# A change to a kernel

A Trainium2 kernel in raw Bass. Each change is traced through the code before it is run; then its result is given, and at the end why.

## The inputs

From the reference program:

~~~python
D_MODEL = 1024
BATCH = 1
SEQ = 128
DEPTH = 1
DEC_BATCH = 1
DEC_SEQ = 1024
PAST_LEN = 128
GRID_W = 64
CONV_WIDTH = 1024
HGRN_HEADS = 8
HGRN_DK = 128
HGRN_DV = 128
HGRN_KW = HGRN_HEADS * HGRN_DK
HGRN_VW = HGRN_HEADS * HGRN_DV
CHUNK = 32
N_EXPERTS = 16
EC_CAPACITY_FACTOR = 2
D_EXPERT = 1024
EPS = 1e-6
PROJ_WIDTHS = (CONV_WIDTH, CONV_WIDTH, CONV_WIDTH, HGRN_KW, HGRN_KW, HGRN_KW,
               HGRN_VW, HGRN_VW, D_MODEL, D_MODEL)
PROJ_TOTAL = sum(PROJ_WIDTHS)
kernel_name = "hybrid_diffusion_conv_hgrn2_ec_moe_step"
_drawn_inputs = setup_inputs
def setup_inputs(seed: int = 0) -> dict:
    key = jax.random.key(seed)
    ks = jax.random.split(key, 24)
    n = jax.random.normal
    D = D_MODEL
    return {
        'x_prompt': n(ks[0], (BATCH, SEQ, D), jnp.float32),
        'x_sample': n(ks[1], (DEC_BATCH, DEC_SEQ, D), jnp.float32),
        'state_hgrn': 0.5 * n(ks[2], (DEC_BATCH, DEPTH, 2, HGRN_HEADS, HGRN_DK, HGRN_DV), jnp.float32),
        'c': n(ks[3], (DEC_BATCH, D), jnp.float32),
        'c_ctx': n(ks[4], (D,), jnp.float32),
        'w_ada': 0.5 * D ** -0.5 * n(ks[5], (DEPTH, D, 6 * D), jnp.float32),
        'b_ada': 0.02 * n(ks[6], (DEPTH, 6 * D), jnp.float32),
        'norm1': 1.0 + 0.05 * n(ks[7], (DEPTH, D), jnp.float32),
        'w_in': D ** -0.5 * n(ks[8], (DEPTH, D, PROJ_TOTAL), jnp.float32),
        'conv_w': 0.5 * n(ks[9], (DEPTH, 3, CONV_WIDTH), jnp.float32),
        'conv_b': 0.02 * n(ks[10], (DEPTH, CONV_WIDTH), jnp.float32),
        'hgrn_lb': 0.1 * n(ks[11], (2, DEPTH + 1, HGRN_KW), jnp.float32),
        'hgrn_onorm': 1.0 + 0.05 * n(ks[12], (DEPTH, HGRN_VW), jnp.float32),
        'w_out_a': CONV_WIDTH ** -0.5 * n(ks[13], (DEPTH, CONV_WIDTH, D), jnp.float32),
        'w_out_b': HGRN_VW ** -0.5 * n(ks[14], (DEPTH, HGRN_VW, D), jnp.float32),
        'w_o': D ** -0.5 * n(ks[15], (DEPTH, D, D), jnp.float32),
        'norm2': 1.0 + 0.05 * n(ks[16], (DEPTH, D), jnp.float32),
        'w_router': D ** -0.5 * n(ks[17], (DEPTH, D, N_EXPERTS), jnp.float32),
        'w_e_gate': D ** -0.5 * n(ks[18], (DEPTH, N_EXPERTS, D, D_EXPERT), jnp.float32),
        'w_e_up': D ** -0.5 * n(ks[19], (DEPTH, N_EXPERTS, D, D_EXPERT), jnp.float32),
        'w_e_down': D_EXPERT ** -0.5 * n(ks[20], (DEPTH, N_EXPERTS, D_EXPERT, D), jnp.float32),
        'final_norm': 1.0 + 0.05 * n(ks[21], (D,), jnp.float32),
    }
def setup_inputs(seed=0):
    import zlib
    import numpy as np
    out = dict(_drawn_inputs(seed))
    spreads = {}
    factors = {'state_hgrn': 8.0, 'conv_b': 8.0, 'hgrn_onorm': 8.0, 'norm2': 5.164}
    for name, (base, spread) in spreads.items():
        noise = np.random.default_rng([zlib.crc32(name.encode()), seed]).standard_normal(out[name].shape)
        drawn = base * np.exp(spread * noise) if base else spread * noise
        out[name] = __import__('jax').numpy.asarray(drawn.astype(out[name].dtype))
    for name, factor in factors.items():
        out[name] = (out[name] * factor).astype(out[name].dtype)
    return out
~~~

## The kernel

This version passes the check below. Parts that the changes do not touch are left out, as marked.

~~~python
from contextlib import ExitStack
import numpy as np
import concourse.bass as bass
from concourse import mybir
from concourse.alu_op_type import AluOpType as ALU
ACT = mybir.ActivationFunctionType
AX = mybir.AxisListType
F32 = mybir.dt.float32
F32R = mybir.dt.float32r
U32 = mybir.dt.uint32
BF16 = mybir.dt.bfloat16
ds = bass.ds
P = 128
D = 1024
KT = D // P
# ... lines 16 to 23 left out
GW = 256
NE = 16
CAP_L = 2 * TL * P // NE
CAP_C = 2 * P // NE
# ... lines 28 to 37 left out
def shape_constants():
# ... lines 39 to 47 left out
    c[:, C_END:C_END + P] = np.where(t % 32 < CAP_C, t % 32 + 1, -1)
    c[:, C_END + P] = np.where(np.arange(P) % 32 < CAP_C, np.arange(P) // 32, 4 * T + np.arange(P) // 32 * CAP_C + np.arange(P) % CAP_C)
# ... lines 50 to 54 left out
class Region:
    def __init__(self, nc, start, end):
        self.nc, self.at, self.end = nc, start, end
    def __call__(self, name, shape, dtype=F32):
        size = int(np.prod(shape[1:])) * (2 if dtype == BF16 else 4)
        t = self.nc.alloc_sbuf_tensor_at(name, shape, dtype, offset=self.at)
        self.at += (size + 31) // 32 * 32
        assert self.at <= self.end, (name, self.at, self.end)
        return t
def trunk(nc, x_prompt, x_sample, state, cond, c_ctx, w_ada, b_ada, norm1, w_in, conv_w, conv_b,
# ... lines 65 to 67 left out
    with ctx:
# ... lines 69 to 85 left out
        x1_d = scratch("x1_d", [T + CAP_C, D])
        h2_d = scratch("h2_d", [T + CAP_C, D])
        PS = [ctx.enter_context(nc.psum_tensor(f"bank{i}", [P, 512], F32)) for i in range(8)]
# ... lines 89 to 97 left out
        W_OFF = keep.at
        W = keep("W", [P, 5, 2, KT, P], F32R)
        W_FULL = nc.alloc_sbuf_tensor_at("W_FULL", [P, 5, 2, KT, P], F32, offset=W_OFF)
        HT_OFF = keep.at
        HT = keep("HT", [P, 2, KT, T], F32R)
        HT_FULL = nc.alloc_sbuf_tensor_at("HT_FULL", [P, 2, KT, T], F32, offset=HT_OFF)
        after_h = keep.at
        we_in = [lasting(f"we_in{i}") for i in range(8)]
# ... lines 106 to 113 left out
        SLOT = KT * GW * 4
        WF = nc.alloc_sbuf_tensor_at("WF", [P, 8, 2, D], F32, offset=W_OFF)
        ORDER_W = [(kind, e, kp) for e in range(-1, NE) for kind in "gdu" for kp in range(4)]
        ORDER_W = [(kind, e + (kind != "d"), kp) for kind, e, kp in ORDER_W]
        ORDER_W = [w for w in ORDER_W if 0 <= w[1] < NE]
        WED_OFF = HT_OFF + KT * T * 4
        WED = nc.alloc_sbuf_tensor_at("WED", [P, 4, KT, GW], F32, offset=WED_OFF)
# ... lines 121 to 392 left out
        after_y0 = br.at
# ... lines 394 to 416 left out
        STEPS = F_STEPS + A_STEPS + G_STEPS
# ... lines 418 to 499 left out
        def expert_rows(eng, q):
            kind, e, kp = ORDER_W[q]
            src = w_e_v["dgu".index(kind)][:, e, 2 * kp:2 * kp + 2, :]
            eng.dma_start(WF[:, q % 8], src).then_inc(we_in[q % 8], 16)
# ... lines 504 to 546 left out
        OBL_FULL = nc.alloc_sbuf_tensor_at("OBL_FULL", [P, KT, T], F32, offset=mg.at)
# ... lines 548 to 556 left out
        AM = nc.alloc_sbuf_tensor_at("AM", [P, KT, GW], F32, offset=W_OFF + 4 * SLOT)
        NB = 2 * KT
        def mod_weights(eng, b):
            eng.dma_start(AM[:], w_ada_v[:, :, 2 * D + b * GW:2 * D + (b + 1) * GW]).then_inc(am_in, 16)
# ... lines 561 to 591 left out
        def merge_sync(sp):
# ... lines 593 to 610 left out
                for b in range(4, NB):
# ... lines 612 to 631 left out
                    if b == KT + 3:
                        for slot in range(4):
                            sp.dma_start(WED[:, slot], w_o_v[:, :, slot * GW:(slot + 1) * GW]).then_inc(wo_in, 16)
# ... lines 635 to 808 left out
        with nc.Block() as block:
# ... lines 810 to 874 left out
            def _(pe):
                def product_step(g, j):
                    kind, at = STEPS[j]
# ... lines 878 to 882 left out
                    first = g == 0 and kind == "f"
                    if first:
                        pe.wait_ge(h_hi, 2 * at + 2)
                    if at == 0:
                        pe.wait_ge(w_lo, g * 10 + ("fwv".index(kind) + 1 if kind in "fwv" else split_of(kind)))
                    slot = {"f": 0, "w": 1, "v": 2, "q": 3, "o": 4, "x": 0, "c": 1, "b": 2, "g": 3, "h": 4}[kind]
                    for i, (a, b) in enumerate(PARTS):
                        if first and b == 1:
                            pe.wait_ge(h_lo, 2 * at + 2)
                        for k in range(KT):
                            ins = nc.tensor.matmul(bank[:, 0:CH], W[:, slot, a, k, :],
                                                   HT[:, b, k, at * CH:(at + 1) * CH],
# ... lines 895 to 1179 left out
            def _(dve):
# ... lines 1181 to 1244 left out
                def decayed(g, m, d):
# ... lines 1246 to 1251 left out
                    for level, size in ((QUARTER, 64), (HALF, P)):
                        w = size // 2
                        el, kl, ql = (x.rearrange("p (b w) -> p b w", w=size) for x in (e[:, level], k, q))
                        first, second = (kl, ql) if d == 0 else (ql, kl)
                        nc.vector.tensor_tensor(el[:, :, 0:w], el[:, :, 0:w], first[:, :, 0:w], ALU.mult)
# ... lines 1257 to 1443 left out
        after_tables = mx.at
# ... lines 1445 to 1452 left out
        WOH = nc.alloc_sbuf_tensor_at("WOH", [P, 4, KT, GW], F32R, offset=W_OFF + 4 * SLOT)
        WOL = nc.alloc_sbuf_tensor_at("WOL", [P, 4, KT, GW], F32R, offset=WED_OFF)
        MIXL = nc.alloc_sbuf_tensor_at("MIXL", [P, KT, T], F32R, offset=hi - KT * T * 4)
# ... lines 1456 to 1463 left out
        MH_FULL = nc.alloc_sbuf_tensor_at("MH_FULL", [P, 2, D], F32, offset=mx.at)
        MH = mx("MH", [P, 2, KT, P], F32R)
# ... lines 1466 to 1525 left out
        with nc.Block() as block:
            @block.sync
            def _(sp):
# ... lines 1529 to 1538 left out
                sp.dma_start(x1_d[T:T + CAP_C, :], x_prompt[0, 0:CAP_C, :]).then_inc(spare_in, 16)
                sp.dma_start(h2_d[T:T + CAP_C, :], x_prompt[0, 0:CAP_C, :]).then_inc(spare_in, 16)
# ... lines 1541 to 1583 left out
            def _(pe):
                def mix_part(i, h, first, last):
                    t = ORDER[i]
                    for n in range(first, last):
# ... lines 1588 to 1593 left out
                        lhs = MIXL[:, k, t * P:(t + 1) * P] if b else MH[:, i % 2, k, :]
                        ins = nc.tensor.matmul(PS[2 * (i % 2) + h][:], lhs,
# ... lines 1596 to 1722 left out
            def _(dve):
# ... lines 1724 to 1772 left out
                def rounds(first, last, lists, top):
                    for r in range(first, last):
# ... lines 1775 to 1867 left out
        NX = CAP_L + CAP_C
        ex = Region(nc, after_tables, hi)
        G2 = ex("G2", [P, D])
        G2C = ex("G2C", [P, GW])
# ... lines 1872 to 1876 left out
        XC = ex("XC", [P, GW])
        XFC_OFF = ex.at + NE % 2 * KT * CAP_L * 4
        XH = ex("XH", [P, 2, KT, CAP_L], F32R)
        XL2 = ex("XL2", [P, 2, KT, CAP_L], F32R)
        XCT = ex("XCT", [P, 2, 2, P])
        SG = ex("SG", [P, D])
        SGC = ex("SGC", [P, GW])
        HH = ex("HH", [P, KT, CAP_L], F32R)
        HL = ex("HL", [P, KT, CAP_L], F32R)
        HC = ex("HC", [P, 2, P])
        YS = ex("YS", [P, D])
        YC = ex("YC", [P, GW])
# ... lines 1889 to 1900 left out
        h_made = sem("h_made")
        l_made = sem("l_made")
        used = sem("used")
        ctx_used = sem("ctx_used")
# ... lines 1905 to 1920 left out
        ys_made = sem("ys_made")
# ... lines 1922 to 1937 left out
        LAST = NE - 1
# ... lines 1939 to 1942 left out
        def at(kind, e, kp):
            return ORDER_W.index((kind, e, kp))
# ... lines 1945 to 1948 left out
        def done(eng, kind, e):
            eng.wait_ge(used, at(kind, e, 3) + 1)
            eng.wait_ge(ctx_used, at(kind, e, 3) + 1)
        with nc.Block() as block:
            @block.sync
            def _(sp):
                sp.dma_start(G2[:], mod_d[1, 3].partition_broadcast(P)).then_inc(g2_in, 16)
                for j in range(4):
                    sp.dma_start(G2C[32 * j:32 * j + 32], mod_d[0, 3, GW * j:GW * j + GW].partition_broadcast(32)) \
                      .then_inc(g2_in, 16)
                for q in range(8, NQ):
                    sp.wait_ge(ctx_used, q - 7)
                    sp.wait_ge(l_made, q - 7)
                    expert_rows(sp, q)
                sp.dma_start(FN[:], final_norm.partition_broadcast(P)).then_inc(fn_in, 16)
                sp.wait_ge(y_out, 32 * LAST)
                sp.wait_ge(ctx_used, at("u", LAST, 3) + 1)
                sp.wait_ge(l_made, at("u", LAST, 3) + 1)
                for t in range(TN):
                    sp.dma_start(residual_tile(t), x1_d[t * P:(t + 1) * P, :]).then_inc(xf_in[t], 16)
                for t in range(TL):
                    sp.wait_ge(f_out, t + 1)
                    sp.dma_start(y_rows[t], residual_tile(t)).then_inc(y_stored[t % 2], 16)
                sp.wait_ge(f_out, len(NORM_ORDER))
                sp.dma_start(y_rows[CTX], residual_tile(CTX)).then_inc(y_ctx, 16)
                sp.wait_ge(y_ctx, 16)
            @block.gpsimd
            def _(pool):
                def fetch(e):
                    pool.wait_ge(idx_made, 2 * e + 2)
                    if e:
                        pool.wait_ge(x_t, 3 * e)
                    pool.indirect_dma_start(XG[:], None, h2_d, bass.IndirectOffsetOnAxis(IDX[:, 0, e:e + 1], 0)) \
                        .then_inc(xg_in, 16)
                    pool.indirect_dma_start(XC[:], None, h2_quarters,
                                            bass.IndirectOffsetOnAxis(IDX[:, 2, e:e + 1], 0)) \
                        .then_inc(xg_in, 16)
                def add_rows(e):
                    pool.wait_ge(ys_made, 3 * e + 3)
                    if e:
                        pool.wait_ge(y_out, 32 * e)
                    pool.indirect_dma_start(x1_d, bass.IndirectOffsetOnAxis(IDX[:, 0, e:e + 1], 0), YS[:], None,
                                            compute_op=ALU.add).then_inc(y_out, 16)
                    pool.indirect_dma_start(x1_quarters, bass.IndirectOffsetOnAxis(IDX[:, 2, e:e + 1], 0), YC[:],
                                            None, compute_op=ALU.add).then_inc(y_out, 16)
                fetch(0)
                fetch(1)
                for e in range(NE):
                    if e + 2 < NE:
                        fetch(e + 2)
                    if e < LAST:
                        add_rows(e)
                pool.wait_ge(y_out, 32 * LAST)
                pool.wait_ge(x_t, 3 * NE)
                pool.indirect_dma_start(XG[:], None, x1_d, bass.IndirectOffsetOnAxis(IDX[:, 0, LAST:LAST + 1], 0)) \
                    .then_inc(xs_in, 16)
                pool.wait_ge(y_stored[0], 64)
                pool.wait_ge(y_stored[1], 64)
                pool.wait_ge(f_out, TL + 1)
                pool.indirect_dma_start(y_sample[0], bass.IndirectOffsetOnAxis(IDX[:, 0, LAST:LAST + 1], 0), XG[:],
                                        None).then_inc(y_slots, 16)
                pool.wait_ge(y_slots, 16)
            @block.tensor
            def _(pe):
                def places(e):
                    pe.wait_ge(oh_made, e + 1)
                    for t in range(TL):
                        nc.tensor.matmul(PS[6][:, 384:389], OH[:, t, :], TB[:, t, e, :],
                                         start=(t == 0), stop=(t == TL - 1))
                    nc.tensor.matmul(PS[6][:, 392:397], OH[:, CTX, :], TB[:, CTX, e, :],
                                     start=True, stop=True).then_inc(place, 1)
                def rows_t(e):
                    pe.wait_ge(xg_in, 32 * e + 32)
                    if e:
                        pe.wait_ge(g_silu, 3 * e)
                    for h in range(2):
                        for k in range(4 * h, 4 * h + 4):
                            ins = nc.tensor.transpose(PS[row_bank(e, h)][:, (k % 4) * P:(k % 4 + 1) * P],
                                                      XG[:, k * P:(k + 1) * P], IDENT)
                        ins.then_inc(x_t, 1)
                    for c in range(2):
                        ins = nc.tensor.transpose(PS[6][:, GW + c * P:GW + (c + 1) * P], XC[:, c * P:(c + 1) * P], IDENT)
                    ins.then_inc(x_t, 1)
                def hidden_t(e):
                    pe.wait_ge(hid, 3 * e + 3)
                    for h in range(2):
                        for k in range(4 * h, 4 * h + 4):
                            ins = nc.tensor.transpose(PS[2 + h][:, (k % 4) * P:(k % 4 + 1) * P],
                                                      SG[:, k * P:(k + 1) * P], IDENT)
                        ins.then_inc(hid_t, 1)
# ... lines 2039 to 2048 stand in the diff
                            pe.wait_ge(xh_made, 2 * e + 2 if e else 1)
                            if e:
                                pe.wait_ge(xl_made, 3 * e + 3)
                                pe.wait_ge(idx_made, 2 * min(e + 1, LAST) + 2)
                        if kind == "d":
                            pe.wait_ge(hh_made, 3 * e + 3)
                            pe.wait_ge(hl_made, 2 * e + 2)
                            if e:
                                pe.wait_ge(ys_made, 3 * e)
                        if kind == "u" and e:
                            pe.wait_ge(hl_made, 2 * e)
                    pe.wait_ge(h_made, q + 1)
                    for kk in range(2):
                        k = 2 * kp + kk
                        for part in (hi_, lo_):
                            if q == 0 and part is lo_:
                                pe.wait_ge(xl_made, 1)
                            for h in range(2):
                                nc.tensor.matmul(PS[bank + h][:], part[:, k, :], WH[:, q % NR_, kk, 512 * h:512 * h + 512],
                                                 start=(k == 0 and part is hi_), stop=False)
                    pe.wait_ge(l_made, q + 1)
                    for kk in range(2):
                        k = 2 * kp + kk
                        for h in range(2):
                            ins = nc.tensor.matmul(PS[bank + h][:], hi_[:, k, :], WL[:, q % NR_, kk, 512 * h:512 * h + 512],
                                                   start=False, stop=(k == KT - 1))
# ... lines 2075 to 2094 stand in the diff
                        rows_t(e + 1)
                    if kp == 2 and kind == "u" and e + 2 < NE:
                        pe.wait_ge(xl_made, 3 * e + 6)
                        places(e + 2)
                places(0)
                pe.wait_ge(idx_made, 2)
                rows_t(0)
                for q in range(NQ):
                    if q == 1:
                        pe.wait_ge(xl_made, 3)
                        places(1)
                    if q == at("d", LAST, 0):
                        hidden_t(LAST)
                    slot(q)
                pe.wait_ge(oht_made, 1)
                pe.wait_ge(ys_made, 3 * LAST + 3)
                for j in range(4):
                    rows = slice(32 * j, 32 * j + CAP_C)
                    ins = nc.tensor.matmul(PS[j][:, 0:GW], OHT[rows, :], YC[rows, :], start=True, stop=True)
                ins.then_inc(last_mm, 1)
            @block.scalar
            def _(act):
                def high(q):
                    act.wait_ge(we_in[q % 8], 16 * (q // 8 + 1))
                    if q >= NR_:
                        act.wait_ge(used, q - NR_ + 1)
                    nc.scalar.activation(WH[:, q % NR_], WF[:, q % 8], ACT.Copy).then_inc(h_made, 1)
                def rows_high(e):
                    for h in range(2):
                        act.wait_ge(x_t, 3 * e + h + 1)
                        if e >= 2:
                            done(act, "u", e - 2)
                        nc.scalar.activation(XH[:, e % 2, 4 * h:4 * h + 4], PS[row_bank(e, h)][:].rearrange("p (k n) -> p k n", k=4),
                                             ACT.Copy).then_inc(xh_made, 1)
                def hidden_high(e):
                    if e:
                        done(act, "d", e - 1)
                    for h in range(2):
                        act.wait_ge(hid_t, 3 * e + h + 1)
                        nc.scalar.activation(HH[:, 4 * h:4 * h + 4], PS[2 + h][:].rearrange("p (k n) -> p k n", k=4),
                                             ACT.Copy).then_inc(hh_made, 1)
                    act.wait_ge(hid_t, 3 * e + 3)
                    nc.scalar.activation(HC[:], PS[7][:, 0:GW].rearrange("p (c n) -> p c n", c=2),
                                         ACT.Copy).then_inc(hh_made, 1)
                def sigmoid(e):
                    done(act, "g", e)
                    if e:
                        act.wait_ge(hid_t, 3 * e)
                    parts = [(SG[:, 0:512], PS[0][:]), (SG[:, 512:D], PS[1][:]), (SGC[:], PS[6][:, 0:GW])]
                    for b, src in parts:
                        nc.scalar.activation(b, src, ACT.Exp, scale=-1.0).then_inc(g_exp, 1)
                    for i, b in enumerate((SG[:], SGC[:])):
                        act.wait_ge(g_exp, 3 * e + i + 2)
                        nc.scalar.activation(b, b, ACT.Ln, bias=1.0).then_inc(g_ln, 1)
                    for i, b in enumerate((SG[:], SGC[:])):
                        act.wait_ge(g_ln, 2 * e + i + 1)
                        nc.scalar.activation(b, b, ACT.Exp, scale=-1.0).then_inc(g_sig, 1)
                for q in range(LEAD - 1):
                    high(q)
                rows_high(0)
                high(LEAD - 1)
                for q in range(NQ):
                    kind, e, kp = ORDER_W[q]
                    if kind == "u" and kp == 2 and e < LAST:
                        rows_high(e + 1)
                    if kind == "g" and kp == 2 and e:
                        hidden_high(e - 1)
                    if (kind, kp) == ("d", 0) and e == LAST:
                        hidden_high(e)
                    elif (kind, kp) == ("d", 0):
                        sigmoid(e + 1)
                    if (kind, e, kp) == ("u", 0, 0):
                        sigmoid(0)
                    if q + LEAD < NQ:
                        high(q + LEAD)
                for i, t in enumerate(NORM_ORDER):
                    if t == SLOTS:
                        act.wait_ge(slot_add, 2)
                    elif t == CTX:
                        act.wait_ge(ctx_add, 1)
                    else:
                        act.wait_ge(xf_in[t], 16)
                    if i:
                        act.wait_ge(f_sq, i)
                    nc.scalar.activation(SG[:], residual_tile(t), ACT.Square, accum_out=RS3[:, 0, i:i + 1]).then_inc(f_sq, 1)
                    act.wait_ge(f_sq, i + 1)
                    nc.scalar.activation(RS3[:, 0, i:i + 1], RS3[:, 0, i:i + 1], ACT.Ln, bias=EPS,
                                         scale=1.0 / D).then_inc(f_ln, 1)
                    act.wait_ge(f_ln, i + 1)
                    nc.scalar.activation(RS3[:, 1, i:i + 1], RS3[:, 0, i:i + 1], ACT.Exp,
                                         scale=-0.5).then_inc(f_rs, 1)
            @block.vector
            def _(dve):
                def one_hot(e):
                    if e:
                        dve.wait_ge(place, e)
                    for t in range(TN):
                        iota = CST[:, C_IOTA:C_IOTA + P] if t < TL else CX[:, 0:P]
                        ins = nc.vector.tensor_scalar(OH[:, t], iota, POST[:, t, e:e + 1], None, ALU.is_equal)
                    ins.then_inc(oh_made, 1)
                def numbers(e):
                    dve.wait_ge(place, e + 1)
                    for i, c in ((0, 384), (1, 392)):
                        nc.vector.tensor_reduce(TW[:, i, e:e + 1], PS[6][:, c + 2:c + 5], AX.X, ALU.add)
                        ins = nc.vector.tensor_scalar(IDX[:, i, e:e + 1], PS[6][:, c:c + 1], PS[6][:, c + 1:c + 2],
                                                      None, ALU.add)
                    ins.then_inc(idx_made, 1)
                    if e == LAST:
                        nc.vector.tensor_scalar(TOKF[:], PS[6][:, 392:393], PS[6][:, 393:394], None, ALU.add)
                    nc.vector.tensor_scalar(TOK4[:], PS[6][:, 392:393], PS[6][:, 393:394], 4.0,
                                            ALU.add, ALU.mult).then_inc(tok4, 1)
                    dve.wait_ge(tok4, e + 1)
                    nc.vector.tensor_tensor(IDX[:, 2, e:e + 1], TOK4[:], CX[:, P:P + 1], ALU.add).then_inc(idx_made, 1)
                def low(q):
                    dve.wait_ge(h_made, q + 1)
                    if q >= NR_:
                        dve.wait_ge(used, q - NR_ + 1)
                    nc.vector.tensor_tensor(WL[:, q % NR_], WF[:, q % 8], WH[:, q % NR_].bitcast(F32),
                                            ALU.subtract).then_inc(l_made, 1)
                def rows_low(e):
                    for h in range(2):
                        dve.wait_ge(xh_made, 2 * e + h + 1)
                        nc.vector.tensor_tensor(XL2[:, e % 2, 4 * h:4 * h + 4], PS[row_bank(e, h)][:].rearrange("p (k n) -> p k n", k=4),
                                                XH[:, e % 2, 4 * h:4 * h + 4].bitcast(F32), ALU.subtract).then_inc(xl_made, 1)
                    dve.wait_ge(x_t, 3 * e + 3)
                    nc.vector.tensor_copy(XCT[:, e % 2], PS[6][:, GW:2 * GW].rearrange("p (c n) -> p c n", c=2)) \
                      .then_inc(xl_made, 1)
                def hidden(e):
                    done(dve, "u", e)
                    dve.wait_ge(g_silu, 3 * e + 3)
                    for b, src in ((SG[:, 0:512], PS[2][:]), (SG[:, 512:D], PS[3][:]), (SGC[:], PS[7][:, 0:GW])):
                        nc.vector.tensor_tensor(b, b, src, ALU.mult).then_inc(hid, 1)
                def hidden_low(e):
                    for h in range(2):
                        dve.wait_ge(hh_made, 3 * e + h + 1)
                        nc.vector.tensor_tensor(HL[:, 4 * h:4 * h + 4], PS[2 + h][:].rearrange("p (k n) -> p k n", k=4),
                                                HH[:, 4 * h:4 * h + 4].bitcast(F32), ALU.subtract).then_inc(hl_made, 1)
                def silu(e):
                    for i, (b, src) in enumerate(((SG[:, 0:512], PS[0][:]), (SG[:, 512:D], PS[1][:]),
                                                  (SGC[:], PS[6][:, 0:GW]))):
                        dve.wait_ge(g_sig, 2 * e + (2 if i == 2 else 1))
# ... lines 2236 to 2241 stand in the diff
                                                   ALU.mult, ALU.mult).then_inc(ys_made, 1)
                    for h in range(2):
                        cols = slice(512 * h, 512 * h + 512)
                        nc.vector.scalar_tensor_tensor(YS[:, cols], PS[4 + h][:], TW[:, 0, e:e + 1], G2[:, cols],
                                                       ALU.mult, ALU.mult).then_inc(ys_made, 1)
                one_hot(0)
                numbers(0)
                one_hot(1)
                low(0)
                rows_low(0)
                for q in range(1, LEAD):
                    low(q)
                numbers(1)
                one_hot(2)
                dve.wait_ge(g2_in, 80)
                for q in range(NQ):
                    kind, e, kp = ORDER_W[q]
                    if (kind, kp) == ("g", 0) and e:
                        hidden(e - 1)
                    if (kind, kp) == ("g", 2) and e:
                        hidden_low(e - 1)
                    if (kind, kp) == ("d", 0) and e == LAST:
                        hidden(e)
                        hidden_low(e)
                    if (kind, kp) == ("d", 1) and e < LAST:
                        silu(e + 1)
                    if (kind, e, kp) == ("u", 0, 1):
                        silu(0)
                    if (kind, kp) == ("u", 0) and e:
                        results(e - 1)
                    if (kind, kp) == ("u", 2) and e < LAST:
                        rows_low(e + 1)
                    if (kind, kp) == ("u", 3):
                        if e + 2 < NE:
                            numbers(e + 2)
                        if e + 3 < NE:
                            one_hot(e + 3)
                    if q + LEAD < NQ:
                        low(q + LEAD)
                nc.vector.tensor_scalar(OHT[:], CST[:, C_IOTA:C_IOTA + P], P * CTX - 1.0, TOKF[:],
                                        ALU.add, ALU.is_equal).then_inc(oht_made, 1)
                def scale(i):
                    x = residual_tile(NORM_ORDER[i])
                    dve.wait_ge(f_rs, i + 1)
                    nc.vector.scalar_tensor_tensor(x, x, RS3[:, 1, i:i + 1], FN[:],
                                                   ALU.mult, ALU.mult).then_inc(f_out, 1)
                dve.wait_ge(fn_in, 16)
                for i in range(TL):
                    scale(i)
                dve.wait_ge(used, at("d", LAST, 3) + 1)
                dve.wait_ge(y_out, 32 * LAST)
                dve.wait_ge(xs_in, 16)
                for h in range(2):
                    cols = slice(512 * h, 512 * h + 512)
                    nc.vector.scalar_tensor_tensor(YS[:, cols], PS[4 + h][:], TW[:, 0, LAST:LAST + 1], G2[:, cols],
                                                   ALU.mult, ALU.mult).then_inc(ys_made, 1)
                for h in range(2):
                    cols = slice(512 * h, 512 * h + 512)
                    dve.wait_ge(ys_made, 3 * LAST + h + 1)
                    nc.vector.tensor_tensor(XG[:, cols], XG[:, cols], YS[:, cols], ALU.add).then_inc(slot_add, 1)
                dve.wait_ge(ctx_used, at("d", LAST, 3) + 1)
                nc.vector.scalar_tensor_tensor(YC[:], PS[7][:, GW:2 * GW], TW[:, 1, LAST:LAST + 1], G2C[:],
                                               ALU.mult, ALU.mult).then_inc(ys_made, 1)
                scale(TL)
                dve.wait_ge(xf_in[CTX], 16)
                dve.wait_ge(last_mm, 1)
                for j in range(4):
                    cols = slice(GW * j, GW * j + GW)
                    ins = nc.vector.tensor_tensor(XFC[:, cols], PS[j][:, 0:GW], XFC[:, cols], ALU.add)
                ins.then_inc(ctx_add, 1)
                scale(TL + 1)
_INS = ['x_prompt', 'x_sample', 'state_hgrn', 'c', 'c_ctx', 'w_ada', 'b_ada', 'norm1', 'w_in', 'conv_w', 'conv_b',
        'hgrn_lb', 'hgrn_onorm', 'w_out_a', 'w_out_b', 'w_o', 'norm2', 'w_router', 'w_e_gate', 'w_e_up',
        'w_e_down', 'final_norm']
_OUTS = [((1, P, D), 'float32'), ((1, TL * P, D), 'float32'), ((1, 1, 2, D // P, P, P), 'float32')]
def kernel(**inputs):
    import numpy as _np
    import concourse.bacc as _bacc
    from concourse import mybir as _mybir
    from concourse.bass_utils import run_bass_kernel_spmd as _run
# ... lines 2322 to 2332 left out
~~~

## The check

Each version is built for the chip and then run in the instruction-level simulator with its race detector on. The run must end, and the outputs must be finite and agree with the reference within bounds. A version can fail by a data race, a semaphore race, a deadlock, NaN or inf, wrong values, a read of memory that it has not written, or a refusal by the build. The simulator fills memory that was never written with NaN and refuses most reads of bytes that still belong to an earlier tile. The race detector takes semaphore waits and drains, with what follows from them, as order. Queue order serves between TensorE's matmuls and transposes, except in the row-tile case below; on another engine it does not order a compute instruction's write after an earlier compute instruction's read, whatever the distance. It also counts as data races, when nothing orders them, two engines on one PSUM bank and 32-partition quadrant, reads included; two matmuls from different row tiles of one tiling mode into one bank and quadrant; and two Pool instructions in which different Q7 cores both read or both write the same 16 partitions, the cores being counted from each operand's start partition. A wait on an engine's compute instruction covers its earlier compute instructions. Most reads of SBUF or PSUM bytes last written under another tensor's name are refused, padding included.

## Change 1, to the kernel above

~~~diff
--- before.py
+++ after.py
@@ -2039,10 +2039,21 @@
                     for c in range(2):
                         ins = nc.tensor.transpose(PS[7][:, c * P:(c + 1) * P], SGC[:, c * P:(c + 1) * P], IDENT)
                     ins.then_inc(hid_t, 1)
+                def context(kind, e, first):
+                    ctx_out = {"g": PS[6][:, 0:GW], "u": PS[7][:, 0:GW], "d": PS[7][:, GW:2 * GW]}[kind]
+                    for c in range(4):
+                        if kind == "u" and e:
+                            pe.wait_ge(we_in[(first + c) % 8], 16 * ((first + c) // 8 + 1))
+                        for k in (2 * c, 2 * c + 1):
+                            lhs = (HC if kind == "d" else XCT[:, e % 2])[:, k % 2, 32 * c:32 * c + CAP_C]
+                            for j in range(4):
+                                ins = nc.tensor.matmul(ctx_out[32 * j:32 * j + CAP_C, :], lhs,
+                                                       WF[:, (first + c) % 8, k % 2, GW * j:GW * j + GW],
+                                                       start=(k == 0), stop=(k == KT - 1))
+                        ins.then_inc(ctx_used, 1)
                 def slot(q):
                     kind, e, kp = ORDER_W[q]
                     bank = {"g": 0, "u": 2, "d": 4}[kind]
-                    ctx_out = {"g": PS[6][:, 0:GW], "u": PS[7][:, 0:GW], "d": PS[7][:, GW:2 * GW]}[kind]
                     hi_, lo_ = (HH, HL) if kind == "d" else (XH[:, e % 2], XL2[:, e % 2])
                     if kp == 0:
                         if kind == "g":
@@ -2075,20 +2086,10 @@
                     ins.then_inc(used, 1)
                     if q == 3:
                         pe.wait_ge(idx_made, 4)
-                    ctx_at = 1 if (kind, e) == ("u", LAST) else 3
-                    if kp == ctx_at:
-                        if kind == "u" and e:
-                            pe.wait_ge(ys_made, 3 * e - 2)
-                        if ctx_at < 3:
-                            pe.wait_ge(h_made, q - kp + 4)
-                        for c in range(4):
-                            for k in (2 * c, 2 * c + 1):
-                                lhs = (HC if kind == "d" else XCT[:, e % 2])[:, k % 2, 32 * c:32 * c + CAP_C]
-                                for j in range(4):
-                                    ins = nc.tensor.matmul(ctx_out[32 * j:32 * j + CAP_C, :], lhs,
-                                                           WF[:, (q - kp + c) % 8, k % 2, GW * j:GW * j + GW],
-                                                           start=(k == 0), stop=(k == KT - 1))
-                            ins.then_inc(ctx_used, 1)
+                    if kp == 3 and (kind != "u" or e == 0):
+                        context(kind, e, q - 3)
+                    if kp == 3 and kind == "d" and e < LAST:
+                        context("u", e + 1, q + 1)
                     if kp == 1 and kind == "g" and e:
                         hidden_t(e - 1)
                     if kp == 1 and kind == "u" and e < LAST:
@@ -2236,6 +2237,7 @@
                         nc.vector.tensor_tensor(b, b, src, ALU.mult).then_inc(g_silu, 1)
                 def results(e):
                     done(dve, "d", e)
+                    dve.wait_ge(ctx_used, at("u", e + 1, 3) + 1)
                     if e:
                         dve.wait_ge(y_out, 32 * e)
                     nc.vector.scalar_tensor_tensor(YC[:], PS[7][:, GW:2 * GW], TW[:, 1, e:e + 1], G2C[:],
~~~

### Trace

1. Hunks in order.
 - A new PE helper `context(kind, e, first)` holds the context matmuls. It touches PS[6] or PS[7], XCT/HC, WF slots `(first + c) % 8` and `ctx_used`. It adds a `we_in` wait for u with e > 0. `ctx_out` moves out of `slot`.
 - In `slot`, the block at `ctx_at` goes. With it go the waits `ys_made >= 3e-2` and, for u of LAST, `h_made >= q-kp+4`. The u context of expert e+1 now runs right after the d context of e.
 - `results(e)` on DVE gains `ctx_used >= at("u", e+1, 3) + 1`.

2. Order of slots. `ORDER_W` gives g0 0-3, u0 4-7, g1 8-11, d0 12-15, u1 16-19, g2 20-23, d1 24-27, u2 28-31, and at the end g15 176-179, d14 180-183, u15 184-187, d15 188-191.

3. Does `ctx_used` still count in slot order? Context g0 gives 4, u0 (at q=7, e == 0, first=4) gives 8, g1 gives 12. At q=15, `context("d", 0, 12)` gives 16 and `context("u", 1, 16)` gives 20. At q=19 neither condition holds. At q=23, g2 gives 24. In the middle, q=99 (d7, at 96-99) gives 100 and then u8 gives 104. At q=183, d14 gives 184 and u15 gives 188. At q=191, `e < LAST` is false, so d15 gives 192. The count is unbroken, and each unit still means "that WF slot was read by PE".

4. WF reads come earlier now: is the data there? At q=15, PE reads WF slots 0..3 holding loads 16..19. The wait is `we_in[(16+c) % 8] >= 16*((16+c)//8+1)` = 48, the same value that ACT's `high(16)` uses. Sync issues load 19 after `ctx_used >= 12` and `l_made >= 12`; PE has already waited `l_made >= 16` in slot 15. The data is ordered by the DMA's full 16. For u0, slot 7 has waited `h_made >= 8`, and ACT waited `we_in` before that. The removed `h_made` wait for u15 is replaced by `we_in`, which is what raw WF needs.

5. Could a later load meet the PE wait of 48? Load 24 on the same semaphore needs `ctx_used >= 17`, raised only after PE's wait and read of load 16. Load 24 also needs `l_made >= 17`, which is behind ACT's read and DVE's `low(16)`. So neither an ambiguous wait nor an early overwrite of WF arises.

6. XCT for u(e+1) at d(e). `rows_low(e+1)` writes it, third increment `xl_made` 3(e+1)+3. PE waits exactly that at kp 0 of g(e+1), which comes before d(e). For e+1=15 the value is 48. Overwriting this half by `rows_low(e+3)` needs `x_t` of a transpose issued by PE much later, and a wait on that covers earlier PE reads. The move only widens the distance.

7. PS[7][:, 0:GW] is overwritten earlier. Its old contents at q=15 are first the u0 result, then the transposed SGC. DVE `hidden(0)` read the u0 result, and `hidden_t(0)` waited `hid >= 3` for it. ACT's copy to HC gives `hh_made` 3, and slot 12 waits `hh_made >= 3*0+3`. Generally 3e+3 covers this for every e. No ACT or DVE read of the first half is open.

8. The second half of the bank holds d(e). Does `start=True` of u(e+1) damage it? Per quadrant j, the d group has run k=0..7 before the u group's k=0 is issued, and matmuls complete in program order. The Trainium skill's page on PSUM says `first_mm` clears written-bits over the bank and quadrant but not the data. The finished d sums remain readable; no two groups are open at once in one quadrant.

9. Bank conflict on PS[7] with the removed `ys_made >= 3e-2`. That wait kept u(e) away from DVE reading d(e-1) in the other half. Now the order is inverted: `results(e)` waits `ctx_used >= 20` for e=0, 32 for e=1, 188 for e=14, so the read starts after u(e+1)'s last matmul. On the other side, what keeps PE's next PS[7] write after that read? The next one is `hidden_t(e+1)` at kp 1 of g(e+2), which waits `hid >= 3(e+1)+3`. `hidden(e + 1)` is behind `results(e)` in DVE issue, and the check states that a wait on an engine's compute instruction covers its earlier compute instructions. Then d(e+1) waits `ys_made >= 3(e+1)` at kp 0. For e=14, `hidden_t(15)` waits `hid >= 48` and slot 188 waits `ys_made >= 45`. Closed on both sides.

10. Did the removed PE wait serve another bank? It stood at kp 3 of u(e), after `rows_t` (kp 1) and `places` (kp 2), so it never ordered those. The g products and context after it write PS[0], PS[1] and PS[6], `hidden_t` at kp 1 writes PS[2], PS[3] and PS[7] behind its own `hid` wait, and `results` reads only 4, 5 and 7. Banks 4 and 5 keep `ys_made >= 3e` at d. For u15 it stood at kp 1, followed by u slots on PS[2] and PS[3]. Nothing else leaned on it.

11. Can the new DVE wait close a cycle? DVE enters `results(0)` at its q=16, with `low` done through at least 15. PE needs `l_made >= 16` for slot 15, then loads 16..19, which need 12 at most for both semaphores. None of these needs `results(0)`. At the end, `results(14)` sits at DVE q=184; PE reaches 188 after slot 183 and loads 184..187, which need counts up to 180. PE's d15 wait on `ys_made >= 45` comes after the contexts. At the first d, `ys_made` is not waited. No cycle.

12. Sync's tail waits `ctx_used >= 188` and `l_made >= 188`, then loads residual tiles. Formerly 188 came at kp 1 of u15, so it implied `used` 186; now it implies 184. Would a residual tile cover something that u15's slots still read? `residual_tile` and `XFC` are left out. `XFC_OFF` with NE % 2 = 0 points at XH[:, 0]; expert 15 uses XH[:, 1], and u14 ended at slot 175. Slots 0..3 of WF would be freed exactly by the two 188 waits. A place needing `used` 186 but not 188 would be odd, though the printed lines cannot exclude it.

13. Operands: lhs, WF slice, 16-row outputs at 32j and the flags have the old shapes and dtypes. `at`, `we_in` and `LAST` are in scope, and `results` runs only for e ≤ 14, so `at("u", e+1, 3)` always exists. HC is rewritten only after `done(act, "d", e-1)`.

14. Weighing: no fault was met. The riskiest access is the early u(e+1) write into PS[7] beside the unread d(e) sums; `dve.wait_ge(ctx_used, at("u", e + 1, 3) + 1)` closes it ahead of the read and the `hid` wait closes it behind. The residual tile addresses are the remaining doubt. The forecast is that the version passes.

Verdict before the run: it passes the check (chance of passing: 90 in 100).

### Result

The version passed the check. It also gave the right result on a Trainium2 chip.

## Why change 1 passed

A near version failed with a data race:

~~~text
PsumBankConflict: PSUM bank conflict (core 0): DVE READ(bank7) and the earlier PE WRITE(bank7) both use PSUM bank 7, partitions 0-31, and nothing orders them: the earlier instruction is PE instruction #10375 and engine DVE is only synchronized with PE instructions through #10366.
Prior Instruction I-15747 :  PE Matmult wait:S[we_in1]>=48 out=[dt.float32@bank7_set:[[512, 16], [1, 256]]] in=[dt.float32@WF_58_set+2048:[[16384, 128], [1, 256]], dt.float32@XCT_14439_set+288:[[512, 128], [1, 16]]] start_tensor_calc=False stop_tensor_calc=False tile_size=(128, 32) tile_position=(0, 0) 
[cut]
~~~

From that version to this one:

~~~diff
--- before.py
+++ after.py
@@ -2238,4 +2238,5 @@
                 def results(e):
                     done(dve, "d", e)
+                    dve.wait_ge(ctx_used, at("u", e + 1, 3) + 1)
                     if e:
                         dve.wait_ge(y_out, 32 * e)
~~~

The easiest place to break is bank 7. `context("u", e + 1, q + 1)` now writes `PS[7][:, 0:GW]` straight after the d context of expert e, while DVE has still to read the d sums from `PS[7][:, GW:2 * GW]` in `results(e)`. The halves are disjoint, but the check's text makes two engines on one bank and 32-partition quadrant a race, and the Trainium skill's page on PSUM says the same of the chip.

`dve.wait_ge(ctx_used, at("u", e + 1, 3) + 1)` holds DVE back. For e=0 it waits for 20, where `done(dve, "d", 0)` asks only 16.

The near version lacks that line. Its PE instruction waits `S[we_in1]>=48` and reads WF at +2048 and XCT at +288: u1, c=1, k=2, j=0. DVE was ordered through #10366, likely the last d0 matmul; the eight matmuls of c=0 follow, so #10375 is the first of c=1. The DVE read is likely the `YC` instruction of `results(0)`.

On the other side, PE next writes bank 7 in `hidden_t(e + 1)`, behind `pe.wait_ge(hid, 3 * e + 3)` with that helper's own `e`, so a value of 3(e+1)+3. That value comes from `hidden(e + 1)`, later in DVE's order than `results(e)`. The sums outlive the `start=True` because only bits are cleared, by the same page. The chip gave the right result for this version; no chip run of the near one is shown.

The trace in hindsight. The forecast was right. Step 9 decided it: it set the removed `ys_made` wait against the new `ctx_used` wait (20, 32, 188) and closed the far side with `hid`. Step 8 covered the cleared bits and step 11 the possible cycle; their counts hold on recount.



Step 12 rested on left-out lines, `residual_tile` and the place of `XFC`, and on "would be odd". The pass shows no race met there in the simulator with `used` guaranteed only to 184 instead of 186.

To carry over. When matmuls are moved ahead of another engine's read of the same PSUM bank and 32-partition quadrant, check that the read waits for the last moved matmul, even if the columns differ, and that the next access to that bank and quadrant by another engine, reads included, waits for the read.
